# A change to a kernel

A Trainium2 kernel in Tile. Each change is traced through the code before it is run; then its result is given, and at the end why.

## The inputs

From the reference program:

~~~python
D_MODEL = 1024
BATCH = 1
SEQ = 256
DEPTH = 2
CHUNK = 64
N_MEM = 256
ROPE_THETA = 10000.0
LN_EPS = 1e-5
POOL_GROUPS = 4
POOL_GROUP_DIM = 128
POOL_WINDOWS = (2, 4, 8, 16)
POOL_WIDTH = POOL_GROUPS * POOL_GROUP_DIM
ATT_HEADS = 8
ATT_HEAD_DIM = 64
ATT_WIDTH = ATT_HEADS * ATT_HEAD_DIM
IDX_HEADS = 8
IDX_HEAD_DIM = 64
TOPK_MAX = 256
Q_BLOCK = 128
MEM_HEADS = 4
MEM_HEAD_DIM = 128
MEM_WIDTH = MEM_HEADS * MEM_HEAD_DIM
N_BRANCH = 3
BRANCH_WIDTH = 512
IN_WIDTHS = (POOL_WIDTH, ATT_WIDTH, ATT_WIDTH, ATT_WIDTH, IDX_HEADS * IDX_HEAD_DIM,
             IDX_HEAD_DIM, IDX_HEADS, MEM_WIDTH, N_BRANCH * D_MODEL)
D_IN = sum(IN_WIDTHS)
N_EXPERTS = 16
N_GROUPS = 4
EXPERTS_PER_GROUP = N_EXPERTS // N_GROUPS
TOP_K_EXPERTS = 2
GROUP_SCORE_TOPK = 2
D_EXPERT = 512
MOE_BLOCK = 128
DN_ALPHA = (2 * DEPTH) ** 0.25
DN_BETA = (8 * DEPTH) ** -0.25
HEAD_DIM = 64
MIX_WIDTH = D_MODEL
N_HEADS_TOTAL = MIX_WIDTH // HEAD_DIM
SWA_HEADS = N_HEADS_TOTAL // 2
WINDOW = 128
def setup_inputs(seed=0):
    out = dict(first_inputs(seed))
    for name, value in second_inputs(seed + 1).items():
        if name != "x":
            out[name + "_2"] = value
    return out
def setup_inputs(seed=0):
    import zlib
    import numpy as np
    out = dict(_drawn_inputs(seed))
    spreads = {}
    factors = {'b_in': 2.811,
     'pool_scale': 5.107,
     'norm1_2': 3.345,
     'swa_q_norm_2': 8.0,
     'swa_k_norm_2': 8.0,
     'swa_sinks_2': 8.0,
     'fox_q_norm_2': 8.0,
     'fox_k_norm_2': 8.0,
     'mlstm_i_bias_2': 64.0,
     'mlstm_out_norm_2': 7.484}
    for name, (base, spread) in spreads.items():
        noise = np.random.default_rng([zlib.crc32(name.encode()), seed]).standard_normal(out[name].shape)
        drawn = base * np.exp(spread * noise) if base else spread * noise
        out[name] = __import__('jax').numpy.asarray(drawn.astype(out[name].dtype))
    for name, factor in factors.items():
        out[name] = (out[name] * factor).astype(out[name].dtype)
    return out
~~~

## The kernel

This version passes the check below. Parts that the changes do not touch are left out, as marked.

~~~python
import math
from contextlib import ExitStack
import concourse.bass as bass
import concourse.tile as tile
from concourse import mybir
F32 = mybir.dt.float32
F32R = mybir.dt.float32r
BF16 = mybir.dt.bfloat16
I32 = mybir.dt.int32
AF = mybir.ActivationFunctionType
OP = mybir.AluOpType
AX = mybir.AxisListType
PSUM = bass.MemoryType.PSUM
P = 128
S = 256
D = 1024
NB = 2
DEPTH = 2
ALPHA = (2 * DEPTH) ** 0.25
NEG = -1.0e30
CAP = 64
NE = 16
RAW_BUFS = 6
T4 = 6
RAW2 = 6
RAW3 = 4
TAIL = 3
LAST = 60
NOFALL = False
LIM = CAP
class Chunk:
    def __init__(self, parts, k, f):
        self.parts, self.k, self.f = parts, k, f
    def rows(self, g, n):
        return self.parts[g // 4][:, g % 4:g % 4 + n]
class Kernel:
    def __init__(self, nc, tc, ctx, I, C, out, dbg=None):
        self.nc, self.tc, self.ctx = nc, tc, ctx
        self.I, self.C, self.out = I, C, out
        self.dbg = dbg or {}
        self.cp = ctx.enter_context(tc.tile_pool(name="const", bufs=1))
        self.first_pool = tc.tile_pool(name="const1", bufs=1, side="right")
        self.cp1 = self.first_pool.__enter__()
        self.xp = ctx.enter_context(tc.tile_pool(name="xp", bufs=1))
        self.rawp = ctx.enter_context(tc.tile_pool(name="raw", bufs=RAW_BUFS))
        self.branch_pool = tc.tile_pool(name="branch", bufs=1, reuse_waits="tile")
        self.RB = self.branch_pool.__enter__()
        self.pp = ctx.enter_context(tc.tile_pool(name="pp", bufs=4, space=PSUM))
        self.n = 0
        self.t(self.RB, [P, 8, S], F32, "gate", 1)
        self.consts()
    def nm(self, s):
        self.n += 1
        return f"{s}_{self.n}"
    def t(self, pool, shape, dt, tag, bufs=None):
        return pool.tile(shape, dt, name=self.nm(tag), tag=tag, bufs=bufs)
    def psd(self):
        return self.t(self.pp, [P, 512], F32, "d")
    def psa(self):
        return self.t(self.pp, [P, 512], F32, "a")
    def dump(self, name, ap):
        if name in self.dbg:
            self.nc.sync.dma_start(self.dbg[name], ap)
    def load(self, src, k, pool=None, tag="raw", bufs=None):
        f = src.shape[1]
        parts = []
        for k0 in range(0, k, 4):
            kk = min(4, k - k0)
            r = self.t(pool or self.rawp, [P, kk * f], F32, tag, bufs)
            v = r.rearrange("p (k f) -> p k f", k=kk)
            self.nc.sync.dma_start(v, src[k0 * P:(k0 + kk) * P].rearrange("(k p) f -> p k f", p=P))
            parts.append(v)
        return Chunk(parts, k, f)
    def split(self, src, shape, pool, tag="w", bufs=3):
        hi = self.t(pool, shape, F32R, tag + "h", bufs)
        lo = self.t(pool, shape, F32R, tag + "l", bufs)
        self.nc.scalar.copy(hi, src)
        self.nc.vector.tensor_tensor(lo, src, hi, OP.subtract)
        return hi, lo
    def mm3(self, ps, sh, sl, mh, ml, start, stop):
        mm = self.nc.tensor.matmul
        mm(ps, sh, mh, start=start, stop=False)
        mm(ps, sh, ml, start=False, stop=False)
        mm(ps, sl, mh, start=False, stop=stop)
    def dense_tok(self, xT, raws, ks=None, pss=None, start=True, stop=True, early=False, late=False, G=2):
        xh, xl = xT
        ks = ks or range(0, raws[0].k, G)
        pss = pss or [[self.psd()[:, :r.f] for _ in range(NB)] for r in raws]
        steps = [(g, h) for g in ks for h in range(len(raws))]
        seen = [[not start] * NB for _ in raws]
        left = [[len(ks) * G] * NB for _ in raws]
        def go(g, h, w, b):
            hi, lo = w
            for k in range(g, g + G):
                c = slice(b * P, b * P + P)
                left[h][b] -= 1
                self.mm3(pss[h][b], xh[:, k, c], xl[:, k, c], hi[:, k - g], lo[:, k - g],
                         not seen[h][b], stop and left[h][b] == 0)
                seen[h][b] = True
        while steps:
            n = TAIL if late or early and len(steps) <= TAIL else 1
            late = False
            part = [(g, h, self.split(raws[h].rows(g, G), [P, G, raws[h].f], self.wp))
                    for g, h in steps[:n]]
            steps = steps[n:]
            for b in range(NB):
                for g, h, w in part:
                    go(g, h, w, b)
        return pss
    def dense_T(self, xT, raw, width=P, G=2, bank=None):
        xh, xl = xT
        K, f = raw.k, raw.f
        m = f // width
        banks = [(bank or self.psd)() for _ in range((m + 1) // 2)]
        outs = [banks[j // 2][:width, (j % 2) * S:(j % 2) * S + S] for j in range(m)]
        for g in range(0, K, G):
            hi, lo = self.split(raw.rows(g, G), [P, G, f], self.wp)
            for k in range(g, g + G):
                for j in range(m):
                    c = slice(j * width, (j + 1) * width)
                    self.mm3(outs[j], hi[:, k - g, c], lo[:, k - g, c], xh[:, k], xl[:, k],
                             k == 0 and j % 2 == 0, k == K - 1 and (j % 2 == 1 or j == m - 1))
        return banks, outs
    def transposed(self, x, pool, tag="big", bufs=4):
        nc = self.nc
        hi = self.t(pool, [P, 8, S], F32R, tag, bufs)
        lo = self.t(pool, [P, 8, S], F32R, tag, bufs)
        for b in range(NB):
            for q in range(2):
                ps = self.psa().rearrange("p (k c) -> p k c", k=4)
                for k in range(4):
                    kk = 4 * q + k
                    nc.tensor.transpose(ps[:, k], x[b][:, kk * P:(kk + 1) * P], self.ident)
                h = hi[:, 4 * q:4 * q + 4, b * P:b * P + P]
                nc.scalar.copy(h, ps)
                nc.vector.tensor_tensor(lo[:, 4 * q:4 * q + 4, b * P:b * P + P], ps, h, OP.subtract)
        return hi, lo
    def power(self, v, pool, tag="pw"):
        y = self.t(pool, [P, 1], F32, tag, 4)
        self.nc.gpsimd.tensor_tensor(y, v, self.half, OP.pow)
        return y
    def bcast(self, pool, src, n, tag, bufs=2, queue=None):
        r = self.t(pool, [P, n], F32, tag, bufs)
        (queue or self.nc.gpsimd).dma_start(r, src.partition_broadcast(P))
        return r
    def consts(self):
        nc = self.nc
        self.ident = self.cp.tile([P, P], F32, name="ident")
        nc.scalar.dma_start(self.ident, self.C["ident"])
        self.cm = self.cp.tile([P, S], F32, name="cm")
        nc.scalar.dma_start(self.cm, self.C["cm"])
        self.half = self.cp.tile([P, 1], F32, name="half")
        nc.gpsimd.memset(self.half, -0.5)
        cp = self.cp1
        k1 = cp.tile([P, 224], F32, name="k1")
        nc.scalar.dma_start(k1, self.C["k1"])
        self.iota, self.inv = k1[:, 128:192], k1[:, 192:224]
        self.tri = cp.tile([P, P], BF16, name="tri")
# ... lines 159 to 161 left out
        self.ones = cp.tile([P, P], BF16, name="ones")
        nc.vector.memset(self.ones, 1.0)
    def rope_tables(self, pool):
        nc, C = self.nc, self.C
        pos_i = pool.tile([P, NB], I32, name="pos_i")
        with nc.allow_non_contiguous_dma("256 positions"):
            nc.scalar.dma_start(pos_i, self.I["positions"][0].rearrange("(b p) -> p b", p=P))
        pos = pool.tile([P, NB], F32, name="pos")
        nc.vector.tensor_copy(pos, pos_i)
        inv = self.inv
        self.cos = self.cp1.tile([P, NB, 64], F32, name="cos")
        self.sin = self.cp1.tile([P, NB, 64], F32, name="sin")
        ang = self.t(pool, [P, NB, 32], F32, "dT", 1)
        turns = self.t(pool, [P, NB, 32], F32, "ik2", 1)
        for b in range(NB):
            nc.vector.tensor_scalar(ang[:, b], inv, pos[:, b:b + 1], None, OP.mult)
        MAGIC = 12582912.0
        nc.vector.tensor_scalar(turns, ang, 1.0 / (2 * math.pi), None, OP.mult)
        nc.vector.tensor_scalar(turns, turns, MAGIC, None, OP.add)
        nc.vector.tensor_scalar(turns, turns, MAGIC, None, OP.subtract)
        c1 = 6.28125
        c2 = 0.0019350051879882812
        c3 = 2 * math.pi - c1 - c2
        for c in (c1, c2, c3):
            nc.vector.scalar_tensor_tensor(ang, turns, -c, ang, OP.mult, OP.add)
        lim = 3.1415925
        nc.vector.tensor_scalar(ang, ang, lim, -lim, OP.min, OP.max)
        nc.scalar.activation(self.sin[:, :, 32:64], ang, AF.Sin)
        nc.vector.tensor_scalar(self.sin[:, :, 0:32], self.sin[:, :, 32:64], -1.0, None, OP.mult)
        nc.scalar.activation(ang, ang, AF.Abs)
        halfpi = pool.tile([P, 1], F32, name="halfpi")
        nc.vector.memset(halfpi, math.pi / 2)
        nc.scalar.activation(self.cos[:, :, 0:32], ang, AF.Sin, bias=halfpi, scale=-1.0)
        nc.vector.tensor_copy(self.cos[:, :, 32:64], self.cos[:, :, 0:32])
    def rope(self, out, x, cos, sin, pool, heads):
        nc = self.nc
        tmp = self.t(pool, [P, 8, 64], F32, "rtmp", 1)[:, :heads]
        cb = cos[:, None, :].to_broadcast([P, heads, 64])
        nc.vector.tensor_tensor(tmp[:, :, 0:32], x[:, :, 32:64],
                                sin[:, None, 0:32].to_broadcast([P, heads, 32]), OP.mult)
        nc.vector.tensor_tensor(tmp[:, :, 32:64], x[:, :, 0:32],
                                sin[:, None, 32:64].to_broadcast([P, heads, 32]), OP.mult)
        nc.vector.tensor_tensor(out, x, cb, OP.mult)
        nc.vector.tensor_tensor(out, out, tmp, OP.add)
    def to_heads_T(self, x, pool, tag, bufs=None):
        nc = self.nc
        o = self.t(pool, [P, 4, S], F32, tag, bufs)
        for b in range(NB):
            ps = self.psa().rearrange("p (k c) -> p k c", k=4)
            for k in range(4):
                nc.tensor.transpose(ps[:, k], x[:, b, k * P:(k + 1) * P], self.ident)
            nc.scalar.copy(o[:, :, b * P:b * P + P], ps)
        return o
    def softmax_rows(self, s, mx, n, pool, scale):
        nc = self.nc
        nb = self.t(pool, [P, 1], F32, "nb", 6)
        nc.vector.tensor_scalar(nb, mx, -scale, None, OP.mult)
        p = self.t(pool, [P, S], F32, "p", 4)[:, :n]
        sm = self.t(pool, [P, 1], F32, "sm", 6)
        nc.scalar.activation(p, s, AF.Exp, bias=nb, scale=scale, accum_out=sm)
        nc.vector.reciprocal(sm, sm)
        nc.scalar.activation(p, p, AF.Copy, scale=sm)
        return p
    def split_out(self, ps, hi, lo):
        self.nc.scalar.copy(hi, ps)
        self.nc.vector.tensor_tensor(lo, ps, hi, OP.subtract)
    def mem_rows(self):
        mem = self.t(self.RB, [P, NB, D], F32, "br", 3)
        self.nc.sync.dma_start(mem, self.I["mem"][0].rearrange("(b p) d -> p b d", p=P))
        return mem
    def mem_T(self, mem):
        return self.transposed([mem[:, b] for b in range(NB)], self.RB, "br", 3)
    def mem_kv(self, l, mT, A):
        nc = self.nc
        w = self.I["w_mem_kv"][l]
        banks, outs = self.dense_T(mT, self.load(w[:, 0:512], 8), bank=self.psa)
        mkT = self.t(A, [P, 4, S], F32, "t4", T4)
        for i, bk in enumerate(banks):
            nc.scalar.copy(mkT[:, 2 * i:2 * i + 2], bk.rearrange("p (j c) -> p j c", j=2))
        pss, = self.dense_tok(mT, [self.load(w[:, 512:1024], 8)], pss=[[self.psa() for _ in range(NB)]])
        mv = self.t(A, [P, NB, 512], F32, "t4", T4)
        for b in range(NB):
            nc.scalar.copy(mv[:, b], pss[b])
        return mkT, mv
    def proj_tok(self, xT, l, c0, M, tag, bufs):
        bias = self.bcast(M, self.I["b_in"][l, c0:c0 + 512], 512, "bias", 1)
        o = self.t(M, [P, NB, 512], F32, tag, bufs)
        pss, = self.dense_tok(xT, [self.load(self.I["w_in"][l][:, c0:c0 + 512], 8)])
        for b in range(NB):
            self.nc.vector.tensor_tensor(o[:, b], pss[b], bias, OP.add)
        return o
    def indexer(self, iqT, ikT, iw, M):
        nc = self.nc
        masks = []
        for b in range(NB):
            n = P * (b + 1)
            acc = self.t(M, [P, S], F32, "iacc", 2)[:, :n]
            per = 512 // n
            for i0 in range(0, 4, per):
                ps = [self.psa().rearrange("p (h n) -> p h n", h=per) for _ in range(2)]
                for i in range(per):
                    for e in range(2):
                        r = slice(64 * e, 64 * e + 64)
                        nc.tensor.matmul(ps[e][:, i], iqT[r, i0 + i, b * P:b * P + P], ikT[r, :n],
                                         start=True, stop=True)
                for e in range(2):
                    rel = self.t(M, [P, 512], F32, "rel", 1).rearrange("p (h n) -> p h n", h=per)
# ... lines 269 to 283 left out
    def pair_scores(self, qT, cols, n, j, m, key):
        sc = [self.psa()[:, 0:m * n].rearrange("p (h n) -> p h n", h=m) for _ in range(2)]
        for hh in range(m):
            for e in range(2):
                r = slice(64 * e, 64 * e + 64)
                self.nc.tensor.matmul(sc[e][:, hh], qT[r, j + hh, cols], key(j + hh, r),
                                      start=True, stop=True)
        return sc
    def weighted(self, po, pr, b, pool, value):
        nc = self.nc
        pt = self.psa().rearrange("p (e k c) -> p e k c", e=2, k=2)[:, :, :b + 1]
        for e in range(2):
            for k in range(b + 1):
                nc.tensor.transpose(pt[:, e, k], pr[e][:, k * P:k * P + P], self.ident)
        pT = self.t(pool, [P, 2, 2, P], F32, "pT", 2)[:, :, :b + 1]
        nc.scalar.copy(pT, pt)
        for k in range(b + 1):
            for e in range(2):
                nc.tensor.matmul(po[64 * e:64 * e + 64], value(e, k), pT[:, e, k],
                                 start=(k == 0), stop=(k == b))
# ... lines 304 to 324 left out
    def branch(self):
        br = self.t(self.RB, [P, 2, 4, S], F32R, "br", 3)
        return br[:, 0], br[:, 1]
    def mem_att(self, mqT, mkT, mv, M, A):
        nc = self.nc
        hi, lo = self.branch()
        scale = P ** -0.5
        for b in range(NB):
            cols = slice(b * P, b * P + P)
            po = self.psa().rearrange("p (j c) -> p j c", j=4)
            for j in range(0, 4, 2):
# ... lines 336 to 343 left out
                for hh in range(2):
                    for k in range(2):
                        nc.tensor.transpose(pt[:, hh, k], pr[hh][:, k * P:k * P + P], self.ident)
                pT = self.t(A, [P, 2, 2, P], F32, "pT", 2)
                nc.scalar.copy(pT, pt)
                for hh in range(2):
                    h = j + hh
                    for k in range(2):
                        nc.tensor.matmul(po[:, h], mv[:, k, h * P:h * P + P], pT[:, hh, k],
                                         start=(k == 0), stop=(k == 1))
            self.split_out(po, hi[:, :, cols], lo[:, :, cols])
        return hi, lo
    def pool_branch(self, u, l, M, A):
        nc = self.nc
        pw = self.t(A, [P, 4, P], F32, "pw", 1)
        nc.sync.dma_start(pw, self.I["pool_w"][l].rearrange("g c e -> c g e"))
        rows = self.t(A, [4, P], F32, "psr", 1)
        nc.gpsimd.dma_start(rows, self.I["pool_scale"][l].rearrange("(g e) -> g e", e=P))
        pst = self.psa()
        nc.tensor.transpose(pst[:, 0:4], rows, self.ident[:4, :4])
        sc = self.t(A, [P, 4], F32, "psc", 1)
        nc.vector.tensor_copy(sc, pst[:, 0:4])
        poolT = self.t(self.RB, [P, 4, 384], F32, "gate", 1)
        nc.gpsimd.dma_start(poolT, self.C["poolT"])
        hi, lo = self.branch()
        for g in range(4):
            c = slice(g * P, g * P + P)
            pd = self.psa()
            nc.tensor.matmul(pd[:, 0:S], u[:, 0, c], poolT[:, g, 0:S], start=True, stop=False)
            nc.tensor.matmul(pd[:, P:S], u[:, 1, c], poolT[:, g, S:S + P], start=False, stop=True)
            dT = self.t(A, [P, S], F32, "dT", 1)
            nc.vector.tensor_copy(dT, pd[:, 0:S])
            pm = self.psa()
            nc.tensor.matmul(pm[:, 0:S], pw[:, g], dT, start=True, stop=True)
            nc.scalar.activation(hi[:, g], pm[:, 0:S], AF.Copy, scale=sc[:, g:g + 1])
            nc.vector.scalar_tensor_tensor(lo[:, g], pm[:, 0:S], sc[:, g:g + 1], hi[:, g],
                                           OP.mult, OP.subtract)
        return hi, lo
    def gates(self, xT, l, n, gb, M):
        g = self.t(self.RB, [P, 8, S], F32, "gate", 1)
        for h in range(2):
            c0 = 3144 + n * D + h * 512
            _, outs = self.dense_T(xT, self.load(self.I["w_in"][l][:, c0:c0 + 512], 8))
            for j, o in enumerate(outs):
                k = 4 * h + j
                self.nc.scalar.activation(g[:, k], o, AF.Tanh, scale=0.5,
                                          bias=gb[:, n * 8 + k:n * 8 + k + 1])
        return g
    def merge(self, acc, g, br, l, n, first, M):
        nc = self.nc
        for h in range(2):
# ... lines 395 to 406 left out
    def ln_stats(self, st, b):
        nc = self.nc
        if b == 0:
            self.mv = self.t(self.cp, [P, NB, 2], F32, "bmv", 2)
            self.rs = self.t(self.cp, [P, NB], F32, "brs", 2)
        mv, rs = self.mv[:, b], self.rs[:, b:b + 1]
        nc.vector.bn_aggr(mv, st)
        nc.gpsimd.tensor_scalar(mv[:, 1:2], mv[:, 1:2], 1e-5, None, OP.add)
        nc.gpsimd.tensor_tensor(rs, mv[:, 1:2], self.half, OP.pow)
        return mv[:, 0:1], rs
    def ln_apply(self, out, r, ms, g, b):
        nc = self.nc
        for h in range(2):
            c = slice(h * 512, h * 512 + 512)
            nc.vector.scalar_tensor_tensor(out[:, c], r[h], ms[0], g[:, c], OP.subtract, OP.mult)
            nc.vector.scalar_tensor_tensor(out[:, c], out[:, c], ms[1], b[:, c], OP.mult, OP.add)
    def ln_apply_aside(self, x, r, g, b):
        nc = self.nc
        nm = self.t(self.cp, [P, NB], F32, "nm", 1)
        nc.gpsimd.tensor_tensor(nm, self.mv[:, :, 0], self.rs, OP.mult)
        nc.gpsimd.tensor_scalar(nm, nm, -1.0, None, OP.mult)
        for t in range(NB):
            for h in range(2):
                nc.scalar.activation(x[:, t, h * 512:h * 512 + 512], r[2 * t + h], AF.Identity,
                                     scale=self.rs[:, t:t + 1], bias=nm[:, t:t + 1])
            nc.gpsimd.tensor_tensor(x[:, t], x[:, t], g, OP.mult)
            nc.gpsimd.tensor_tensor(x[:, t], x[:, t], b, OP.add)
    def ln_rows(self, g, b):
        r = self.t(self.RB, [P, 2, D], F32, "gate", 1)
        self.nc.gpsimd.dma_start(r[:, 0], g.partition_broadcast(P))
        self.nc.gpsimd.dma_start(r[:, 1], b.partition_broadcast(P))
        return r[:, 0], r[:, 1]
    def first_pools(self, l):
        tc = self.tc
        self.wp_ = tc.tile_pool(name=f"wp{l}", bufs=3, reuse_waits="tile")
        self.wp = self.wp_.__enter__()
        self.M_ = tc.tile_pool(name=f"mix{l}", bufs=1, reuse_waits="tile")
        self.M = self.M_.__enter__()
        self.A_ = tc.tile_pool(name=f"att{l}", bufs=1, side="right", reuse_waits="tile")
        self.A = self.A_.__enter__()
    def first_mix(self, l, x, mem):
        nc, tc, I = self.nc, self.tc, self.I
        M, A = self.M, self.A
        mkT, mv = mem
        rows = self.t(M, [28, P], F32, "brow", 1)
        nc.scalar.dma_start(rows, I["b_in"][l, 2632:6216].rearrange("(j p) -> j p", p=P))
        xT = self.transposed([x[:, b] for b in range(NB)], M)
# ... lines 454 to 466 left out
        _, (o72,) = self.dense_T(xT, wik, 72, 4)
        ikw_T = self.t(A, [72, S], F32, "dT", 1)
        nc.scalar.copy(ikw_T, o72)
        ps = self.psa().rearrange("p (b c) -> p b c", b=2)
# ... lines 471 to 481 left out
        ps = self.psa()
# ... lines 483 to 487 left out
        def roped(c0):
            z = self.proj_tok(xT, l, c0, A, "t4", T4)
            zr = self.t(A, [P, NB, 512], F32, "t4", T4)
            for b in range(NB):
                self.rope(zr[:, b].rearrange("p (h d) -> p h d", d=64),
                          z[:, b].rearrange("p (h d) -> p h d", d=64),
                          self.cos[:, b], self.sin[:, b], A, 8)
            return self.to_heads_T(zr, A, "t4", T4)
# ... lines 496 to 507 left out
        self.R2_ = tc.tile_pool(name=f"raw2_{l}", bufs=1, side="right", reuse_waits="tile")
# ... lines 509 to 511 left out
        acc = self.t(M, [P, 8, S], F32, "big", 4)
        for i, (n, br) in enumerate(((2, br_mem), (0, br_pool), (1, br_dsa))):
# ... lines 514 to 547 left out
        pool, bufs = {"raw2": (lambda: self.R2, RAW2), "br": (lambda: self.RB, 3),
                      "raw": (lambda: self.rawp, None), "raw3": (lambda: self.R3, RAW3),
                      "gate": (lambda: self.RB, 1)}[tag]
        return self.t(pool(), [P, 2, 2, 512], F32, tag, bufs)
    def pair_weights(self, l, p, part, n):
        w = self.I[part]
        r = self.slot()
        k, c = (n % 2, slice(n // 2 * 512, n // 2 * 512 + 512)) if part == "w2" else (n, slice(0, 512))
        for a in range(2):
            self.nc.sync.dma_start(r[:, a], w[l, 2 * p + a][2 * k * P:2 * (k + 1) * P, c]
                                   .rearrange("(k p) f -> p k f", p=P))
        return r
    def expert_weights(self, l, p, part):
        return [self.pair_weights(l, p, part, n) for n in range(4)]
    def router_weights(self):
        nc, cp = self.nc, self.cp1
        self.wr = cp.tile([P, 8, NE], F32, name="wr")
        with nc.allow_non_contiguous_dma("64-byte rows, once"):
            nc.scalar.dma_start(self.wr, self.I["w_router"].rearrange("(k p) e -> p k e", p=P))
        self.rbias = cp.tile([P, NE], F32, name="rbias")
        nc.scalar.dma_start(self.rbias, self.I["router_bias"].partition_broadcast(P))
        nc.gpsimd.tensor_scalar(self.rbias, self.rbias, 0.5, None, OP.add)
        self.gs = cp.tile([P, NB, 8], F32, name="gs")
        nc.gpsimd.memset(self.gs, NEG)
        self.best = cp.tile([P, NB, 8], F32, name="best")
        nc.gpsimd.memset(self.best, -NEG)
    def token_columns(self, x, b, E, tag="xg"):
        nc = self.nc
        xT = self.t(E, [P, 8, P], F32, tag, 2)
        for q in range(2):
            ps = self.psa().rearrange("p (k c) -> p k c", k=4)
            for k in range(4):
                c = slice((4 * q + k) * P, (4 * q + k + 1) * P)
                nc.tensor.transpose(ps[:, k], x[:, b, c], self.ident)
            if b and q:
                nc.vector.tensor_copy(xT[:, 4 * q:4 * q + 4], ps)
            else:
                nc.scalar.copy(xT[:, 4 * q:4 * q + 4], ps)
        return xT
    def route(self, x, E):
# ... lines 588 to 617 left out
        sel = self.t(E, sh, BF16, "rsel", 1)
# ... lines 619 to 623 left out
        nc.tensor.matmul(pk[:, 32:48], self.ones, sel[:, 0], start=True, stop=False)
        nc.tensor.matmul(pk[:, 32:48], self.ones, sel[:, 1], start=False, stop=True)
        rk = self.t(E, sh, F32, "rrk", 1)
        nc.vector.scalar_tensor_tensor(rk, pk[:, 0:32].rearrange("p (b e) -> p b e", b=NB), 1.0, sel,
                                       OP.add, OP.mult)
        return sc, sel, rk, pk
    def gate_weights(self, sc, sel, pk, E):
        nc = self.nc
        sh = [P, NB, NE]
        most = self.t(E, [P, 1], F32, "rmost", 1)
        nc.vector.tensor_reduce(most, pk[:, 32:48], AX.X, OP.max)
# ... lines 635 to 637 left out
        G = self.t(E, sh, F32, "rG", 1)
# ... lines 639 to 641 left out
        nc.vector.reciprocal(gsum, gsum)
        nc.vector.tensor_tensor(G, G, gsum[:, :, None].to_broadcast(sh), OP.mult)
        return G, most_i
    def overflow(self, l, x, acc, rk, G, E):
        nc, I = self.nc, self.I
        mm = nc.tensor.matmul
        Go = self.t(E, [P, NB, NE], F32, "oG", 1)
        nc.vector.tensor_scalar(Go, rk, LIM + 0.5, None, OP.is_gt)
        nc.vector.tensor_tensor(Go, Go, G, OP.mult)
        xT = [self.token_columns(x, b, E, "y") for b in range(NB)]
        for e in range(NE):
            hT = [self.t(E, [P, 4, P], F32, "hT", 2) for _ in range(NB)]
            for f in range(4):
                hs = []
                for w in ("w1", "w3"):
                    ps = self.psa()[:, 0:S].rearrange("p (b c) -> p b c", b=NB)
                    for k0 in (0, 4):
                        wt = self.t(E, [P, 4, P], F32, "sl", 1)
                        nc.sync.dma_start(wt, I[w][l, e][k0 * P:k0 * P + 512, f * P:f * P + P]
                                          .rearrange("(k p) f -> p k f", p=P))
                        for k in range(4):
                            for b in range(NB):
                                mm(ps[:, b], wt[:, k], xT[b][:, k0 + k],
                                   start=(k0 + k + b == 0), stop=(k0 + k + b == 8))
                    hs.append(ps)
                for b in range(NB):
                    nc.scalar.activation(hT[b][:, f], hs[0][:, b], AF.Silu)
                    nc.vector.tensor_tensor(hT[b][:, f], hT[b][:, f], hs[1][:, b], OP.mult)
            ps = self.psa()[:, 0:S].rearrange("p (b c) -> p b c", b=NB)
            for b in range(NB):
                mm(ps[:, b], Go[:, b, e:e + 1].to_broadcast([P, P]), self.ident, start=True, stop=True)
                nc.vector.tensor_tensor(hT[b], hT[b], ps[:, b, None, :].to_broadcast([P, 4, P]), OP.mult)
            for h in range(2):
                for k in range(4):
                    w2 = self.t(E, [P, 512], F32, "sl", 1)
                    nc.sync.dma_start(w2, I["w2"][l, e][k * P:k * P + P, h * 512:h * 512 + 512])
                    for b in range(NB):
                        mm(acc[2 * b + h], hT[b][:, k], w2, start=False, stop=False)
    def moe(self, l, x, pre):
        nc, tc, I = self.nc, self.tc, self.I
        mm = nc.tensor.matmul
        self.R3_ = tc.tile_pool(name=f"raw3_{l}", bufs=1, reuse_waits="tile")
        self.R3 = self.R3_.__enter__()
        with tc.tile_pool(name=f"moe{l}", bufs=1, reuse_waits="tile") as E:
            sc, sel, rk, pk = self.route(x, E)
            acc = [self.psd() for _ in range(4)]
            for b in range(NB):
                for h in range(2):
                    mm(acc[2 * b + h], self.alpha, x[:, b, h * 512:h * 512 + 512], start=True, stop=False)
            def slots(p):
                s = self.t(E, [P, NB, 2, CAP], F32, "sel", 2)
                sh = [P, NB, 2, CAP]
                nc.vector.tensor_tensor(s, self.iota[:, None, None, :].to_broadcast(sh),
                                        rk[:, :, 2 * p:2 * p + 2, None].to_broadcast(sh), OP.is_equal)
                return s.rearrange("p b e s -> p b (e s)")
            def gather(s):
                g_ = self.t(E, [P, 8, P], F32, "xg", 2)
                for k in range(0, 8, 4):
                    ps = self.psa().rearrange("p (k s) -> p k s", k=4)
                    for kk in range(4):
                        c = slice((k + kk) * P, (k + kk) * P + P)
                        for b in range(NB):
                            mm(ps[:, kk], x[:, b, c], s[:, b], start=(b == 0), stop=(b == 1))
                    nc.vector.tensor_copy(g_[:, k:k + 4], ps)
                return g_
            def back(p, s):
# ... lines 708 to 711 left out
                for b in range(NB):
                    mm(ps[:, S:S + 2], s[:, b], G[:, b, 2 * p:2 * p + 2], start=(b == 0), stop=(b == 1))
                sT = self.t(E, [P, NB, P], F32R, "selT", 2)
                nc.scalar.copy(sT, pT)
                g = self.t(E, [P, 1], F32, "gsl", 2)
                for a in range(2):
                    nc.vector.tensor_copy(g[64 * a:64 * a + 64], ps[64 * a:64 * a + 64, S + a:S + a + 1])
                return sT, g
            def hidden(w, g_):
                hs = []
                for i in range(2):
                    ps = self.psa()
                    for k in range(8):
                        for a in range(2):
                            mm(ps[64 * a:64 * a + 64], g_[:, k, 64 * a:64 * a + 64],
                               w[i][k // 2][:, a, k % 2], start=(k == 0), stop=(k == 7))
                    hs.append(ps)
                sl = self.t(E, [P, 512], F32, "sl", 1)
                nc.scalar.activation(sl, hs[0], AF.Silu)
                nc.vector.tensor_tensor(sl, sl, hs[1], OP.mult)
                return sl
            def turned(sl):
                ps = self.psa()
                for k in range(4):
                    nc.tensor.transpose(ps[:, k * P:k * P + P], sl[:, k * P:k * P + P], self.ident)
                hT = self.t(E, [P, 4, P], F32, "hT", 2)
                nc.scalar.copy(hT, ps.rearrange("p (k c) -> p k c", k=4))
                return hT
            def result(p, w, hT, sT, gsl):
                ys = []
                for h in range(2):
                    ps = self.psa()
                    for k in range(4):
                        for a in range(2):
                            mm(ps[64 * a:64 * a + 64], hT[:, k, 64 * a:64 * a + 64],
                               w[2 * h + k // 2][:, a, k % 2], start=(k == 0), stop=(k == 3))
                    y = self.t(E, [P, 2, 512], F32R, "y", 2)
                    nc.scalar.activation(y[:, 0], ps, AF.Copy, scale=gsl)
                    nc.vector.scalar_tensor_tensor(y[:, 1], ps, gsl, y[:, 0], OP.mult, OP.subtract)
                    ys.append(y)
                    scatter(p, [(b, h) for b in range(NB)], ys, sT)
            def scatter(p, order, ys, sT):
                for b, h in order:
                    for i in range(2):
                        mm(acc[2 * b + h], sT[:, b], ys[h][:, i],
                           start=False, stop=(p == 7 and i == 1))
            mT = None
            s = slots(0)
            g_ = gather(s)
            G, most = self.gate_weights(sc, sel, pk, E)
            nxt = [self.expert_weights(l, 1, n) for n in ("w1", "w3")]
            if not NOFALL:
                n = nc.values_load(most[0:1, 0:1], min_val=0, max_val=S)
                with tc.If(n > LIM):
                    self.overflow(l, x, acc, rk, G, E)
            for p in range(8):
                if p == 5 and l < DEPTH - 1:
                    mem = self.mem_rows()
                w = pre if p == 0 else nxt if p == 1 else []
                w += [self.expert_weights(l, p, n) for n in ("w1", "w3", "w2")[len(w):]]
                if p == 6:
                    g, bb = self.ln_rows(I["ln2_g"][l], I["ln2_b"][l])
                    if l < DEPTH - 1:
                        mT = self.mem_T(mem)
                sl = hidden(w, g_)
                sT, gsl = back(p, s)
                hT = turned(sl)
                if p < 7:
                    s = slots(p + 1)
                    g_ = gather(s)
                result(p, w[2], hT, sT, gsl)
        self.R3_.__exit__(None, None, None)
        self.R2_.__exit__(None, None, None)
        return acc, (g, bb), mT
    def last_norm(self, r, g, b, out):
        nc = self.nc
        st = [self.t(self.cp, [P, 2, 6], F32, "bst", 2) for _ in range(NB)]
        for t, h in ((0, 0), (1, 0), (0, 1), (1, 1)):
            nc.vector.bn_stats(st[t][:, h], r[2 * t + h])
            if h == 1:
                ms = self.ln_stats(st[t], t)
                self.ln_apply(out[:, t], r[2 * t:2 * t + 2], ms, g, b)
    def second_params(self):
        self.C2_ = self.tc.tile_pool(name="const2", bufs=1, reuse_waits="tile")
        self.C2 = self.C2_.__enter__()
    def second_constants(self):
        nc, C = self.nc, self.C
        k2 = self.C2.tile([P, 896], F32, name="k2")
        nc.scalar.dma_start(k2, C["k2"])
        self.cos2 = k2[:, 0:128].rearrange("p (b d) -> p b d", b=NB)
        self.sin2 = k2[:, 128:256].rearrange("p (b d) -> p b d", b=NB)
        self.swm, self.cz, self.trii = k2[:, 256:512], k2[:, 512:768], k2[:, 768:896]
        self.onesf = self.C2.tile([P, P], F32, name="onesf")
        nc.gpsimd.memset(self.onesf, 1.0)
        self.next_params = self.layer_params(0)
    def gain_row(self, src):
        return self.bcast(self.cp, src, D, "grow", 1)
    def layer_params(self, l):
        nc, I, N = self.nc, self.I, self.C2
        gq = self.bcast(N, I["swa_q_norm_2"][l], 64, "gq", 1, nc.scalar)
        gk = self.bcast(N, I["swa_k_norm_2"][l], 64, "gk", 1, nc.scalar)
        fg = self.t(N, [P, 2, 64], F32, "fg", 1)
        nc.scalar.dma_start(fg[:, 0], I["fox_q_norm_2"][l].partition_broadcast(P))
        nc.scalar.dma_start(fg[:, 1], I["fox_k_norm_2"][l].partition_broadcast(P))
        nc.gpsimd.tensor_scalar(fg[:, 0], fg[:, 0], 0.125, None, OP.mult)
        sinks = self.bcast(N, I["swa_sinks_2"][l], 8, "sinks", 1, nc.scalar)
        fb = self.t(N, [P, 8], F32, "fbias", 1)
        nc.scalar.dma_start(fb[:, 0:4], I["fox_f_bias_2"][l].partition_broadcast(P))
        nc.scalar.dma_start(fb[:, 4:8], I["mlstm_f_bias_2"][l].partition_broadcast(P))
        ibias = self.bcast(N, I["mlstm_i_bias_2"][l], 4, "ibias", 1, nc.scalar)
        og = self.bcast(N, I["mlstm_out_norm_2"][l].rearrange("h d -> (h d)"), 256, "og", 1, nc.scalar)
        nc.gpsimd.tensor_scalar(og, og, 0.5, None, OP.mult)
        tabs = {}
        for name, g in (("q", gq), ("k", gk)):
            c = self.t(N, [P, NB, 64], F32, "cos" + name, 1)
            s_ = self.t(N, [P, NB, 64], F32, "sin" + name, 1)
            sh = [P, NB, 32]
            nc.gpsimd.tensor_tensor(c, self.cos2, g[:, None, :].to_broadcast([P, NB, 64]), OP.mult)
            nc.gpsimd.tensor_tensor(s_[:, :, 0:32], self.sin2[:, :, 0:32],
                                    g[:, None, 32:64].to_broadcast(sh), OP.mult)
            nc.gpsimd.tensor_tensor(s_[:, :, 32:64], self.sin2[:, :, 32:64],
                                    g[:, None, 0:32].to_broadcast(sh), OP.mult)
            tabs[name] = (c, s_)
        return tabs, fg, sinks, fb, ibias, og
    def scaled(self, x, g):
        r = self.t(self.rawp, [P, NB, D], F32, "raw")
        for b in range(NB):
            for h in range(2):
                c = slice(h * 512, h * 512 + 512)
                self.nc.vector.tensor_tensor(r[:, b, c], x[:, b, c], g[:, c], OP.mult)
        return r
    def mean_squares(self, x, junk, pool):
        nc = self.nc
        ms = []
        for b in range(NB):
            ss = self.t(pool, [P, 1], F32, "ss", 2)
            nc.scalar.activation(junk[:, 1 - b], x[:, b], AF.Square, accum_out=ss)
            nc.vector.tensor_scalar(ss, ss, 1.0 / D, 1e-6, OP.mult, OP.add)
            ms.append(ss)
        return ms
    def head_rstd(self, z, heads, N, tag, eps=1e-6):
        nc = self.nc
        sq = self.t(N, [P, 640], F32, "junk", 1)[:, :heads * 64]
        nc.scalar.activation(sq, z, AF.Square)
        v = self.t(N, [P, heads], F32, tag + "v", 2)
        nc.vector.tensor_reduce(v, sq.rearrange("p (h d) -> p h d", d=64), AX.X, OP.add)
        nc.vector.tensor_scalar(v, v, 1.0 / 64, eps, OP.mult, OP.add)
        y = self.t(N, [P, heads], F32, tag + "y", 2)
        nc.gpsimd.tensor_tensor(y, v, self.half.to_broadcast([P, heads]), OP.pow)
        return y
# ... lines 862 to 878 left out
    def second_layer(self, l, x, last, rows):
        nc, tc, I = self.nc, self.tc, self.I
        with ExitStack() as es:
            self.wp = es.enter_context(tc.tile_pool(name=f"wq{l}", bufs=3, side="right",
                                                   reuse_waits="tile"))
            N = es.enter_context(tc.tile_pool(name=f"sec{l}", bufs=1, reuse_waits="tile"))
# ... lines 885 to 888 left out
            def project(c0, w):
                pss, = self.dense_tok(hT, [self.load(I["w_in_2"][l][:, c0:c0 + w], 8)], late=(c0 == 1536))
                if not rs:
                    rs.extend(self.power(m, N, "rms") for m in self.mean_squares(x, rows, N))
                nc.scalar.activation(z[:, 0, c0:c0 + w], pss[0], AF.Copy, scale=rs[0])
                nc.vector.tensor_scalar(z[:, 1, c0:c0 + w], pss[1], rs[1], None, OP.mult)
# ... lines 895 to 937 left out
            def down(j, u):
                w = [self.load(I["w_ff2_2"][l][j * 512:j * 512 + 512, h * 512:h * 512 + 512], 4)
                     for h in range(2)]
                self.dense_tok(u, w, pss=acc,
                               start=(j == 0), stop=(j == 7), early=(j == 7))
# ... lines 943 to 1023 left out
    def over_sum(self, s, sm, more=None):
        nc = self.nc
        if more is not None:
            nc.vector.tensor_tensor(sm, sm, more, OP.add)
        nc.vector.reciprocal(sm, sm)
        nc.scalar.activation(s[:, 0], s[:, 0], AF.Copy, scale=sm[:, 0:1])
        nc.vector.tensor_scalar(s[:, 1], s[:, 1], sm[:, 1:2], None, OP.mult)
# ... lines 1031 to 1041 left out
        ps = self.psa()
# ... lines 1043 to 1047 left out
        rows = self.t(N, [P, NB, P], F32, "grows", 1)
# ... lines 1049 to 1052 left out
        ps = self.psa()
# ... lines 1054 to 1058 left out
    def row_of(self, h, r):
        return self.ident[r, r.start + h:r.start + h + 1].to_broadcast([64, P])
# ... lines 1061 to 1169 left out
def constants():
# ... lines 1171 to 1185 left out
    rows = [np.arange(1, CAP + 1), 10000.0 ** (-np.arange(32) / 32)]
    rows = np.concatenate(rows).astype(np.float32)
    c["k1"] = np.concatenate([tri, np.tile(rows, (P, 1))], 1)
    pos = np.arange(S, dtype=np.float32)[:, None] * rows[None, 64:]
    pos = pos.astype(np.float32).astype(np.float64)
    co, si = np.cos(pos), np.sin(pos)
    def blocks(a):
        return a.astype(np.float32).reshape(NB, P, 64).transpose(1, 0, 2).reshape(P, 128)
# ... lines 1194 to 1200 left out
_INS = [
    "x", "mem", "positions", "w_in", "b_in", "pool_w", "pool_scale", "w_mem_kv", "w_br", "w_out",
    "ln1_g", "ln1_b", "w_router", "router_bias", "w1", "w3", "w2", "ln2_g", "ln2_b", "norm1_2",
    "w_in_2", "swa_q_norm_2", "swa_k_norm_2", "swa_sinks_2", "fox_q_norm_2", "fox_k_norm_2",
    "fox_f_bias_2", "mlstm_i_bias_2", "mlstm_f_bias_2", "mlstm_out_norm_2", "w_out_2", "norm2_2",
    "w_ff1_2", "w_ff2_2",
]
def build(nc, tc, I, C, out):
    with ExitStack() as ctx:
        k = Kernel(nc, tc, ctx, I, C, out)
        x = k.t(k.xp, [P, NB, D], F32, "x")
        k.first_pools(0)
        mT = k.mem_T(k.mem_rows())
        k.rope_tables(k.A)
        k.router_weights()
        mem = k.mem_kv(0, mT, k.A)
        nc.sync.dma_start(x, I["x"][0].rearrange("(b p) d -> p b d", p=P))
        for l in range(DEPTH - 1):
            acc, norm, mT = k.moe(l, x, k.first_mix(l, x, mem))
            k.first_pools(l + 1)
            mem = k.mem_kv(l + 1, mT, k.A)
            k.last_norm(acc, *norm, x)
        g1 = k.gain_row(I["norm1_2"][0])
        acc, (g, b), _ = k.moe(DEPTH - 1, x, k.first_mix(DEPTH - 1, x, mem))
        gg = k.t(k.RB, [P, 2, D], F32, "br", 3)
        nc.gpsimd.tensor_tensor(gg[:, 0], g, g1, OP.mult)
        nc.gpsimd.tensor_tensor(gg[:, 1], b, g1, OP.mult)
        rows = k.t(k.rawp, [P, NB, D], F32, "raw")
        k.last_norm(acc, gg[:, 0], gg[:, 1], rows)
        k.ln_apply_aside(x, acc, g, b)
        k.branch_pool.__exit__(None, None, None)
        k.first_pool.__exit__(None, None, None)
        k.second_params()
        for l in range(DEPTH):
            rows = k.second_layer(l, x, l == DEPTH - 1, rows)
        k.C2_.__exit__(None, None, None)
def kernel(**inputs):
    import numpy as np
    import concourse.bacc as bacc
    from concourse.bass_utils import run_bass_kernel_spmd
    nc = bacc.Bacc("TRN2", target_bir_lowering=False, num_devices=1)
    arrays, I, C = {}, {}, {}
    for names, aps, prefix in ((((n, inputs[n]) for n in _INS), I, "in_"),
                               (constants().items(), C, "const_")):
        for name, a in names:
# ... lines 1246 to 1248 left out
            aps[name] = nc.dram_tensor(key, a.shape, mybir.dt.from_np(a.dtype), kind="ExternalInput").ap()
    out = nc.dram_tensor("out_0_dram", (1, S, D), F32, kind="ExternalOutput").ap()
# ... lines 1251 to 1255 left out
~~~

## The check

Each version is built for the chip and then run in the instruction-level simulator with its race detector on. The run must end, and the outputs must be finite and agree with the reference within bounds. A version can fail by a data race, a semaphore race, a deadlock, NaN or inf, wrong values, a read of memory that it has not written, or a refusal by the build. The simulator fills memory that was never written with NaN and refuses most reads of bytes that still belong to an earlier tile. Tile gives a tile its slot at its first write; tiles of one tag take their slots in the order in which the code first writes them, while other ready work may be reordered; a deadlock over slots is found when the kernel is built.

## Change 1, to the kernel above

~~~diff
--- before.py
+++ after.py
@@ -23,7 +23,7 @@
 RAW_BUFS = 6
 T4 = 6
 RAW2 = 6
-RAW3 = 4
+RAW3 = 5
 TAIL = 3
 LAST = 60
 NOFALL = False
@@ -225,23 +225,33 @@
     def split_out(self, ps, hi, lo):
         self.nc.scalar.copy(hi, ps)
         self.nc.vector.tensor_tensor(lo, ps, hi, OP.subtract)
-    def mem_rows(self):
+    def mem_rows(self, w=None):
+        nc = self.nc
         mem = self.t(self.RB, [P, NB, D], F32, "br", 3)
-        self.nc.sync.dma_start(mem, self.I["mem"][0].rearrange("(b p) d -> p b d", p=P))
-        return mem
+        if w is None:
+            nc.sync.dma_start(mem, self.I["mem"][0].rearrange("(b p) d -> p b d", p=P))
+            return mem, None
+        parts = [self.t(self.rawp, [P, 4, 512], F32, "raw") for _ in range(2)]
+        for b in range(NB):
+            nc.sync.dma_start(mem[:, b], self.I["mem"][0, b * P:b * P + P])
+            nc.sync.dma_start(parts[0][:, 2 * b:2 * b + 2], w[2 * b * P:2 * (b + 1) * P]
+                              .rearrange("(k p) f -> p k f", p=P))
+        nc.sync.dma_start(parts[1], w[4 * P:].rearrange("(k p) f -> p k f", p=P))
+        return mem, Chunk(parts, 8, 512)
     def mem_T(self, mem):
         return self.transposed([mem[:, b] for b in range(NB)], self.RB, "br", 3)
-    def mem_kv(self, l, mT, A):
+    def mem_kv(self, l, mT, A, wv=None):
         nc = self.nc
         w = self.I["w_mem_kv"][l]
+        pss, = self.dense_tok(mT, [wv or self.load(w[:, 512:1024], 8)],
+                              pss=[[self.psa() for _ in range(NB)]], late=True)
+        mv = self.t(A, [P, NB, 512], F32, "t4", T4)
+        for b in range(NB):
+            nc.scalar.copy(mv[:, b], pss[b])
         banks, outs = self.dense_T(mT, self.load(w[:, 0:512], 8), bank=self.psa)
         mkT = self.t(A, [P, 4, S], F32, "t4", T4)
         for i, bk in enumerate(banks):
             nc.scalar.copy(mkT[:, 2 * i:2 * i + 2], bk.rearrange("p (j c) -> p j c", j=2))
-        pss, = self.dense_tok(mT, [self.load(w[:, 512:1024], 8)], pss=[[self.psa() for _ in range(NB)]])
-        mv = self.t(A, [P, NB, 512], F32, "t4", T4)
-        for b in range(NB):
-            nc.scalar.copy(mv[:, b], pss[b])
         return mkT, mv
     def proj_tok(self, xT, l, c0, M, tag, bufs):
         bias = self.bcast(M, self.I["b_in"][l, c0:c0 + 512], 512, "bias", 1)
@@ -364,7 +374,7 @@
         sc = self.t(A, [P, 4], F32, "psc", 1)
         nc.vector.tensor_copy(sc, pst[:, 0:4])
         poolT = self.t(self.RB, [P, 4, 384], F32, "gate", 1)
-        nc.gpsimd.dma_start(poolT, self.C["poolT"])
+        nc.sync.dma_start(poolT, self.C["poolT"])
         hi, lo = self.branch()
         for g in range(4):
             c = slice(g * P, g * P + P)
@@ -650,7 +660,8 @@
         nc.vector.tensor_tensor(Go, Go, G, OP.mult)
         xT = [self.token_columns(x, b, E, "y") for b in range(NB)]
         for e in range(NE):
-            hT = [self.t(E, [P, 4, P], F32, "hT", 2) for _ in range(NB)]
+            hT = [self.t(E, [P, 4, P], F32, "xg", 2) if b else self.t(E, [P, 4, P], F32, "hT", 1)
+                  for b in range(NB)]
             for f in range(4):
                 hs = []
                 for w in ("w1", "w3"):
@@ -734,7 +745,7 @@
                 ps = self.psa()
                 for k in range(4):
                     nc.tensor.transpose(ps[:, k * P:k * P + P], sl[:, k * P:k * P + P], self.ident)
-                hT = self.t(E, [P, 4, P], F32, "hT", 2)
+                hT = self.t(E, [P, 4, P], F32, "hT", 1)
                 nc.scalar.copy(hT, ps.rearrange("p (k c) -> p k c", k=4))
                 return hT
             def result(p, w, hT, sT, gsl):
@@ -766,7 +777,7 @@
                     self.overflow(l, x, acc, rk, G, E)
             for p in range(8):
                 if p == 5 and l < DEPTH - 1:
-                    mem = self.mem_rows()
+                    mem, _ = self.mem_rows()
                 w = pre if p == 0 else nxt if p == 1 else []
                 w += [self.expert_weights(l, p, n) for n in ("w1", "w3", "w2")[len(w):]]
                 if p == 6:
@@ -805,7 +816,7 @@
         nc.gpsimd.memset(self.onesf, 1.0)
         self.next_params = self.layer_params(0)
     def gain_row(self, src):
-        return self.bcast(self.cp, src, D, "grow", 1)
+        return self.bcast(self.C2, src, D, "grow", 1)
     def layer_params(self, l):
         nc, I, N = self.nc, self.I, self.C2
         gq = self.bcast(N, I["swa_q_norm_2"][l], 64, "gq", 1, nc.scalar)
@@ -1210,18 +1221,19 @@
         k = Kernel(nc, tc, ctx, I, C, out)
         x = k.t(k.xp, [P, NB, D], F32, "x")
         k.first_pools(0)
-        mT = k.mem_T(k.mem_rows())
+        rows, wv = k.mem_rows(I["w_mem_kv"][0][:, 512:1024])
+        mT = k.mem_T(rows)
+        mem = k.mem_kv(0, mT, k.A, wv)
         k.rope_tables(k.A)
         k.router_weights()
-        mem = k.mem_kv(0, mT, k.A)
         nc.sync.dma_start(x, I["x"][0].rearrange("(b p) d -> p b d", p=P))
         for l in range(DEPTH - 1):
             acc, norm, mT = k.moe(l, x, k.first_mix(l, x, mem))
             k.first_pools(l + 1)
             mem = k.mem_kv(l + 1, mT, k.A)
             k.last_norm(acc, *norm, x)
-        g1 = k.gain_row(I["norm1_2"][0])
         acc, (g, b), _ = k.moe(DEPTH - 1, x, k.first_mix(DEPTH - 1, x, mem))
+        g1 = k.bcast(k.RB, I["norm1_2"][0], D, "br", 3)
         gg = k.t(k.RB, [P, 2, D], F32, "br", 3)
         nc.gpsimd.tensor_tensor(gg[:, 0], g, g1, OP.mult)
         nc.gpsimd.tensor_tensor(gg[:, 1], b, g1, OP.mult)
~~~

### Trace

1. Hunks in order.
 - `RAW3` goes from 4 to 5: tag `raw3`, one more 8 KiB slot.
 - `mem_rows(w)` optionally loads the value half of `w_mem_kv` into two `raw` tiles, interleaved with `mem` (tag `br`) on the sync queue.
 - `mem_kv` does the value product first, with `late=True`, then the key product (tags `wh`, `wl`, `t4`, PSUM `a`).
 - `poolT` (tag `gate`) loads from the sync queue instead of gpsimd.
 - `overflow` puts `hT[1]` in tag `xg` and `hT[0]` in `hT`; tag `hT` drops from 2 to 1, also in `turned`.
 - `mem_rows` in `moe` unpacks a pair.
 - `gain_row` moves from `cp` to `C2`.
 - `build` moves `mem_kv(0)` before `rope_tables`, and `g1` becomes a `br` tile loaded after the last `moe`.

2. Space in `moe`. `RAW3` adds 8192 bytes, `hT` gives back 2048, and `grow` leaving `cp` gives back 4096, so the net is +2048. In bytes per partition:
 - `xp` 8192, `raw` 6 x 8192 = 49152, `RB` 4 x 8192 = 32768, `raw2` 49152, `raw3` 40960: 180224.
 - `E`: `xg` 8192, `y` 8192, `sel` 2048, `selT` 2048, `sl` 2048, `hT` 2048: 24576, making 204800.
 - `cp`: `ident` 512, `cm` 1024, about 320 for norm tiles and `half`: about 1860.
 - `cp1`: `k1` 896, `tri` 256, `ones` 256, `cos` and `sin` 1024, `wr` 512, three of 64: 3136.

 That is about 209800. The Trainium skill's SBUF page gives about 208 KiB usable. About 3000 remain for the routing tiles; the printed ones (`oG` 128, `rsel` 64, `rrk` 128, `rG` 128, `rmost`, `gsl`) are under 600. Several in `route` and `gate_weights` are left out; at 128 bytes or less for a [P, 2, 16] F32 tile, about eighteen more would fit. It looks tight but sufficient; the exact total cannot be formed.

3. `mem_rows(w)` indices. For `b=0`, rows 0..255 go to `parts[0][:, 0:2]`; for `b=1`, rows 256..511 go to `[:, 2:4]`; rows 512..1023 go to `parts[1]`. `Chunk.rows(g, 2)` reads `parts[g // 4][:, g % 4:g % 4 + 2]`: g=0 and 2 from part 0, g=4 and 6 from part 1. Every element is written. `mem[:, b]` takes 128 rows of 1024, both halves covered. `parts` uses two of six `raw` slots, and the later `load` two more. `wv or self.load(...)`: `Chunk` defines neither `__len__` nor `__bool__`, so it is truthy.

4. `dense_tok(..., late=True)`. `steps` has four entries, g = 0, 2, 4, 6. Does the first trip hold too many `w` tiles? n = `TAIL` = 3, and `split` uses bufs=3 for `wh` and for `wl`, so exactly three pairs are live. Then b=0 runs g=0,2,4 and b=1 the same. Next `late = False`, and the fourth split takes the slot freed by g=0 after its b=1 matmuls, none of which depend on the fourth. `left` starts at 8 per batch and reaches 0 at g=6, k=7, which sets stop; `seen` gives start only at k=0. The two `psa` tiles are separate banks, so neither start flag clears the other's bits. No cycle.

5. `mem_kv` afterwards. `mv` then `mkT` take `t4` slots, two of six as earlier, and the return order `mkT, mv` is unchanged. PSUM `a`: two banks for values and two for keys, of four; the earlier transpose banks are released by their copies. In layer 1 `acc` holds the four `d` banks, and `mem_kv` uses only `psa`, so `last_norm` after it is not needed to free anything here.

6. `rope_tables` after `mem_kv`. It writes `cos`, `sin` in `cp1` and temporaries `dT`, `ik2` in `A`; `mem_kv` reads none of them. `mem_T` needs `ident`, loaded in `consts`. All is defined before first reads in `first_mix`.

7. `poolT` on sync. Could the queue block on the single `gate` slot? In layer 1 the previous holder is `ln_rows`, read by `last_norm`, which precedes `first_mix` in the code. Its inputs are `acc` and those rows; the weight loads feeding `acc` come earlier in code. No DMA coded after `poolT` is needed to release the slot. The source is the same AP; whether it is F32 like the tile is decided in a left-out part of `constants()`; a cast would need gpsimd, per the Trainium skill's DMA page. Every printed constant is made with `astype(np.float32)`, and the F32 matmul against `u` suits that.

8. `xg` in `overflow`. Two slots. `route` is left out, though `token_columns` has default tag `xg`; those tiles end with routing. `g_ = gather(s)` is written before the `If` and is read by `hidden` after it, so it keeps one slot. `hT[1]` for e=0 takes the other. For e=1 does the rotation fall on `g_`? Slots come from a free pool, so the one released by e=0's last `mm(acc[2 * b + h], hT[b][:, k], w2, ...)` is taken again, through e=15. `xT` there uses tag `y`, so it takes no `xg` slot. A 2 KiB tile fits a 4 KiB slot. After the `If`, `gather` for p=1 takes the slot freed by e=15, while `g_` is released by `hidden(w, g_)`.

9. `hT` with one slot. In `overflow` only `hT[0]` uses it; e+1's Silu write waits on e's matmuls, which need nothing from e+1. In the main loop `turned` for p+1 follows `result(p, ...)`, the last reader of `hT`. This costs overlap only.

10. `raw3` with five slots. `slot` is partly left out, so how tags are cycled is not visible. The printed allocation passes `RAW3` as bufs, so count and pool agree. Weights are consumed in pair order by `hidden` and `result`, so an extra slot likely brings no cycle.

11. `g1` and `gg`. After the last `moe`, `br` holds no live mem tiles (`l < DEPTH - 1` is false) and weights in it have been read by `result(7)`. `g1` [P, 1024] takes one slot and `gg` another, of three. gpsimd multiplies SBUF by SBUF, legal. `g1` is written by its broadcast DMA before both reads. `g, b` stay in `gate` for `ln_apply_aside`, before `branch_pool` exits.

12. `gain_row` in `C2`. `build` no longer calls it before `second_params()`, so `self.C2` exists at any call in `second_layer` (partly left out). The 4 KiB moves from `cp` to `C2`, so the second phase total is unchanged. `C2` overlays old `RB` space with `reuse_waits="tile"`, which orders its first writes behind the old readers.

13. Weighing: no certain fault was found. The riskiest new access is `hT[1]` in `xg` while `g_` is live; it closes because the release by the `w2` matmuls frees the second slot each expert. The remaining doubt is the few KiB of SBUF in `moe`, with some routing tiles unseen. The forecast is that the version builds and passes.

Verdict before the run: it passes the check (chance of passing: 82 in 100).

### Result

The version deadlocked.

~~~text
DeadlockException: Deadlock detected!
Tile raw2_1153_6790 (needed by I-6791, InstDMACopy from kernel.py::567) is waiting for a slot of tag 'raw2' of pool 'raw2_0' (bufs=6); all of that tag's slots are held by raw2_365_1578, raw2_366_1581, raw2_367_1584, raw2_368_1587, raw2_369_1590, raw2_370_1593.
Tile br_1175_6917 (needed by I-6918, InstDMACopy from kernel.py::567) is waiting for a slot of tag 'br' of pool 'branch' (bufs=3); all of that tag's slots are held by br_506_2743, br_507_2746, br_508_2749.
Tile raw_1178_6926 (needed by I-6927, InstDMACopy from kernel.py::567) is waiting for a slot of tag 'raw' of pool 'raw' (bufs=6); all of that tag's slots are held by raw_509_2752, raw_510_2755, raw_511_2758, raw_561_3042, raw_562_3045, raw_563_3048.
Tile sel_1164_6853 (needed by I-6854, InstTensorTensor from kernel.py::705) is waiting for a slot of tag 'sel' of pool 'moe0' (bufs=2); all of that tag's slots are held by sel_1144_6732, sel_553_3008.
Tile xg_577_3111 (needed by I-3080, BassTileConditionalBlock from kernel.py::776) is waiting for a slot of tag 'xg' of pool 'moe0' (bufs=2); only 1 of that tag's slots is held (by xg_554_3010), but this control-flow block can't start until as many are free as its body uses.
Tile raw3_1200_7053 (needed by I-7054, InstDMACopy from kernel.py::567) is waiting for a slot of tag 'raw3' of pool 'raw3_0' (bufs=5); all of that tag's slots are held by raw3_564_3051, raw3_565_3054, raw3_566_3057, raw3_567_3060, raw3_568_3063.
Tile gate_1205_7068 (needed by I-7069, InstDMACopy from kernel.py::567) is waiting for a slot of tag 'gate' of pool 'branch' (bufs=1); all of that tag's slots are held by gate_1152_6787.
If the tiles on a line above must be live at the same time, raise bufs= for their tag or give some of them another tag.
  line 1263, in kernel: with tile.TileContext(nc) as tc:
~~~

## Trying a fix

Step 8 treated `xg` as a rotation through its second slot. The `xg` line says otherwise: the `If` block starts only when as many slots are free as its body uses. Change 1 put all sixteen `hT[1]` tiles of `overflow` in `xg` with bufs=2, so the body claims both slots. `xg_554_3010` is `g_ = gather(s)`, written before the `If` and read by `hidden(w, g_)` after it, so the block waits for a tile that only later work can free. The `sel` and weight-slot lines (`raw2`, `br`, `raw`, `raw3`, `gate`) follow from the stalled block. One repair is room for `hT[1]` in a tag empty at the `If`. Restoring `hT` to 2 costs 2048 bytes of a tight total. `selT` is first written by `back`, after the `If`, and its two 1024-byte slots exactly hold `hT[1]` as two halves. No other printed place has an `If`.

~~~diff
--- before.py
+++ after.py
@@ -661,6 +661,7 @@
         xT = [self.token_columns(x, b, E, "y") for b in range(NB)]
         for e in range(NE):
-            hT = [self.t(E, [P, 4, P], F32, "xg", 2) if b else self.t(E, [P, 4, P], F32, "hT", 1)
-                  for b in range(NB)]
+            h0 = self.t(E, [P, 4, P], F32, "hT", 1)
+            h1 = [self.t(E, [P, 2, P], F32, "selT", 2) for _ in range(2)]
+            hT = [[h0[:, f] for f in range(4)], [h1[f // 2][:, f % 2] for f in range(4)]]
             for f in range(4):
                 hs = []
@@ -677,10 +678,11 @@
                     hs.append(ps)
                 for b in range(NB):
-                    nc.scalar.activation(hT[b][:, f], hs[0][:, b], AF.Silu)
-                    nc.vector.tensor_tensor(hT[b][:, f], hT[b][:, f], hs[1][:, b], OP.mult)
+                    nc.scalar.activation(hT[b][f], hs[0][:, b], AF.Silu)
+                    nc.vector.tensor_tensor(hT[b][f], hT[b][f], hs[1][:, b], OP.mult)
             ps = self.psa()[:, 0:S].rearrange("p (b c) -> p b c", b=NB)
             for b in range(NB):
                 mm(ps[:, b], Go[:, b, e:e + 1].to_broadcast([P, P]), self.ident, start=True, stop=True)
-                nc.vector.tensor_tensor(hT[b], hT[b], ps[:, b, None, :].to_broadcast([P, 4, P]), OP.mult)
+                for f in range(4):
+                    nc.vector.tensor_tensor(hT[b][f], hT[b][f], ps[:, b], OP.mult)
             for h in range(2):
                 for k in range(4):
@@ -688,5 +690,5 @@
                     nc.sync.dma_start(w2, I["w2"][l, e][k * P:k * P + P, h * 512:h * 512 + 512])
                     for b in range(NB):
-                        mm(acc[2 * b + h], hT[b][:, k], w2, start=False, stop=False)
+                        mm(acc[2 * b + h], hT[b][k], w2, start=False, stop=False)
     def moe(self, l, x, pre):
         nc, tc, I = self.nc, self.tc, self.I
~~~

The body no longer uses `xg`, so `g_` may live across the block. It now claims one `hT` slot, two of `selT`, one of `sl` and two of `y`, none held by a printed tile that outlives the block. `sT` for p=0 comes later in code and waits, as `sl` does already. No slot grows, and each half is 2 x 128 x 4 = 1024 bytes. The four multiplications equal the broadcast one. Left-out lines, total space and the other moves of the change could still hide a fault, but a pass is likely. Chance of passing: 84 in 100.

The patched version passed the check.

The run confirms that freeing the block from tag `xg` ends the deadlock, that the total space is enough, and that the values hold in the simulator; the patched version was not run on a chip. The patch cures the fault for the check. It replaces the move of `hT[1]` to `xg` and keeps the rest of the change, `hT` with one slot included. The list of claimed slots before the run leaves out `oG` and the PSUM tag `a`, which the body also uses, as it did before the change. The run does not show whether the `If` body was entered, so it does not by itself bear out the values computed there. The other hunks passed only together, so none is proven alone.

## Why change 1 failed

The rule that decides the case comes from the message: a control-flow block "can't start until as many are free as its body uses". The count is taken before the block starts. The sixteen `hT[1]` tiles share the two slots of `xg`, and the message shows the block asking for both although one was free.

In the kernel before the change both `hT` tiles had their own tag with bufs=2, and no printed tile of that tag was live across the block.

On a chip. The build stops while the instructions are being ordered, so no program exists and nothing reaches a chip.

The trace in hindsight. Step 8 went wrong. It saw that `g_` keeps one slot, then wrote "Slots come from a free pool, so the one released by e=0's last `mm(acc[2 * b + h], hT[b][:, k], w2, ...)` is taken again, through e=15". That treats the body as ordinary unrolled code. The body sits under `with tc.If(n > LIM):`, which is scheduled as one unit. It was assumed without checking that one free slot would satisfy a body that allocates the tag once per expert.

Step 13 then named this same access as the riskiest and closed it with the same argument.

Step 9 holds for `hT`: on the printed lines its only other use in `moe` is `turned`, coded after the block, and the patched version still runs with that one slot.

To carry over. When a change moves a tile inside a `tc.If` body onto another tag, list the tiles of that tag that are written before the block and read after it, and require the slots the body uses to be free besides them. Slots can be passed along inside the body, as those of `hT` and `sl` with bufs=1 are, but a body that allocates a tag many times may need every slot of that tag free before it starts.
